# Unrolling the per-engine loops over mixer blocks and feed-forward blocks at build time

A Trainium2 kernel in raw Bass, reviewed for correctness before it was run.

## The reference

~~~python
import jax, jax.numpy as jnp
from jax import lax
import numpy as np
D_MODEL = 1024
BATCH = 1
SEQ = 2048
DEPTH = 1
MEM_LEN = 256
GLA_HEADS = 4
GLA_DK = D_MODEL // 16
GLA_DV = D_MODEL // 8
GLA_KW = GLA_HEADS * GLA_DK
GLA_WIDTH = GLA_HEADS * GLA_DV
GLA_GATE_RANK = 16
GLA_TAU = 16.0
GLA_CHUNK = 64
CONV_CH = D_MODEL // 4
CONV_WIDTH = 3
XA_HEADS = 4
XA_DH = D_MODEL // 16
XA_WIDTH = XA_HEADS * XA_DH
MIX_WIDTH = GLA_WIDTH + CONV_CH + XA_WIDTH
IN_SIZES = (GLA_KW, GLA_KW, GLA_WIDTH, GLA_WIDTH, GLA_GATE_RANK,
            CONV_CH, CONV_CH, CONV_CH, XA_WIDTH)
IN_COLS = sum(IN_SIZES)
D_FF = 4 * D_MODEL
LN_EPS = 1e-5
RMS_EPS = 1e-6
kernel_name = "hybrid_gla_shortconv_memxattn_deepnorm"
def layer_norm(x, g, b):
    xf = x.astype(jnp.float32)
    mu = jnp.mean(xf, axis=-1, keepdims=True)
    var = jnp.mean(jnp.square(xf - mu), axis=-1, keepdims=True)
    y = (xf - mu) * lax.rsqrt(var + LN_EPS)
    return (y * g.astype(jnp.float32) + b.astype(jnp.float32)).astype(x.dtype)
def rms_norm(x, g):
    xf = x.astype(jnp.float32)
    y = xf * lax.rsqrt(jnp.mean(jnp.square(xf), axis=-1, keepdims=True) + RMS_EPS)
    return y * g.astype(jnp.float32)
def gla_chunked(q, k, v, log_a):
    B, S, H, dk = q.shape
    dv = v.shape[-1]
    C = GLA_CHUNK
    N = S // C
    def to_chunks(t):
        return t.astype(jnp.float32).reshape(B, N, C, H, t.shape[-1]).transpose(1, 0, 3, 2, 4)
    qc, kc, vc, ac = to_chunks(q), to_chunks(k), to_chunks(v), to_chunks(log_a)
    causal = jnp.tril(jnp.ones((C, C), dtype=bool))
    def step(state, inp):
        q_, k_, v_, a_ = inp
        b = jnp.cumsum(a_, axis=2)
        o_inter = jnp.einsum('bhck,bhkv->bhcv', q_ * jnp.exp(b), state)
        diff = b[:, :, :, None, :] - b[:, :, None, :, :]
        decay = jnp.exp(jnp.where(causal[:, :, None], diff, -jnp.inf))
        scores = jnp.einsum('bhik,bhjk,bhijk->bhij', q_, k_, decay)
        o_intra = jnp.einsum('bhij,bhjv->bhiv', scores, v_)
        b_last = b[:, :, -1:, :]
        k_dec = k_ * jnp.exp(b_last - b)
        state = (jnp.exp(b_last[:, :, 0, :])[..., None] * state
                 + jnp.einsum('bhck,bhcv->bhkv', k_dec, v_))
        return state, o_inter + o_intra
    s0 = jnp.zeros((B, H, dk, dv), jnp.float32)
    _, o = lax.scan(step, s0, (qc, kc, vc, ac))
    return o.transpose(1, 0, 3, 2, 4).reshape(B, S, H, dv)
def causal_short_conv(u, w):
    width = w.shape[0]
    S = u.shape[1]
    up = jnp.pad(u, ((0, 0), (width - 1, 0), (0, 0)))
    return sum(up[:, i:i + S, :] * w[i] for i in range(width))
def memory_cross_attention(q, mk, mv):
    s = jnp.einsum('bshd,bmhd->bhsm', q, mk).astype(jnp.float32) * (q.shape[-1] ** -0.5)
    p = jax.nn.softmax(s, axis=-1).astype(mv.dtype)
    return jnp.einsum('bhsm,bmhd->bshd', p, mv)
def hybrid_mixer(h, mem, w_in, w_gate_up, b_gate, conv_w, gla_norm_g, w_mem_kv, w_out):
    B, S, _ = h.shape
    z = h @ w_in
    offsets = [int(o) for o in np.cumsum(IN_SIZES)[:-1]]
    q, k, v, g, a_low, c_b, c_c, c_h, xq = jnp.split(z, offsets, axis=-1)
    q = q.reshape(B, S, GLA_HEADS, GLA_DK) * (GLA_DK ** -0.5)
    k = k.reshape(B, S, GLA_HEADS, GLA_DK)
    v = v.reshape(B, S, GLA_HEADS, GLA_DV)
    log_a = jax.nn.log_sigmoid((a_low @ w_gate_up + b_gate).astype(jnp.float32)) / GLA_TAU
    log_a = log_a.reshape(B, S, GLA_HEADS, GLA_DK)
    o = gla_chunked(q, k, v, log_a)
    o = rms_norm(o, gla_norm_g).astype(h.dtype)
    y_gla = (o * jax.nn.silu(g.reshape(B, S, GLA_HEADS, GLA_DV))).reshape(B, S, GLA_WIDTH)
    y_conv = c_b * causal_short_conv(c_c * c_h, conv_w)
    M = mem.shape[1]
    mk, mv = jnp.split(mem @ w_mem_kv, 2, axis=-1)
    y_xa = memory_cross_attention(xq.reshape(B, S, XA_HEADS, XA_DH),
                                  mk.reshape(B, M, XA_HEADS, XA_DH),
                                  mv.reshape(B, M, XA_HEADS, XA_DH)).reshape(B, S, XA_WIDTH)
    return jnp.concatenate([y_gla, y_conv, y_xa], axis=-1) @ w_out
def setup_inputs(seed: int = 0) -> dict:
    key = jax.random.key(seed)
    ks = jax.random.split(key, 20)
    f32 = jnp.float32
    beta = (8.0 * DEPTH) ** -0.25
    def nrm(k, shape, scale):
        return jax.random.normal(k, shape, f32) * scale
    L = DEPTH
    return {
        "x": jax.random.normal(ks[0], (BATCH, SEQ, D_MODEL), f32),
        "mem": jax.random.normal(ks[1], (BATCH, MEM_LEN, D_MODEL), f32),
        "w_in": nrm(ks[2], (L, D_MODEL, IN_COLS), D_MODEL ** -0.5),
        "w_gate_up": nrm(ks[3], (L, GLA_GATE_RANK, GLA_KW), GLA_GATE_RANK ** -0.5),
        "b_gate": nrm(ks[4], (L, GLA_KW), 0.1),
        "conv_w": nrm(ks[5], (L, CONV_WIDTH, CONV_CH), CONV_WIDTH ** -0.5),
        "gla_norm_g": 1.0 + nrm(ks[6], (L, GLA_DV), 0.02),
        "w_mem_kv": nrm(ks[7], (L, D_MODEL, 2 * XA_WIDTH), D_MODEL ** -0.5),
        "w_out": nrm(ks[8], (L, MIX_WIDTH, D_MODEL), beta * MIX_WIDTH ** -0.5),
        "ln1_g": 1.0 + nrm(ks[9], (L, D_MODEL), 0.02),
        "ln1_b": nrm(ks[10], (L, D_MODEL), 0.02),
        "w_ff1": nrm(ks[11], (L, D_MODEL, D_FF), D_MODEL ** -0.5),
        "w_ff2": nrm(ks[12], (L, D_FF, D_MODEL), beta * D_FF ** -0.5),
        "ln2_g": 1.0 + nrm(ks[13], (L, D_MODEL), 0.02),
        "ln2_b": nrm(ks[14], (L, D_MODEL), 0.02),
    }
def reference(x, mem, w_in, w_gate_up, b_gate, conv_w, gla_norm_g, w_mem_kv, w_out,
              ln1_g, ln1_b, w_ff1, w_ff2, ln2_g, ln2_b):
    alpha = (2.0 * DEPTH) ** 0.25
    for l in range(DEPTH):
        mix = hybrid_mixer(x, mem, w_in[l], w_gate_up[l], b_gate[l], conv_w[l],
                           gla_norm_g[l], w_mem_kv[l], w_out[l])
        x = layer_norm(alpha * x + mix, ln1_g[l], ln1_b[l])
        ff = jnp.square(jax.nn.relu(x @ w_ff1[l])) @ w_ff2[l]
        x = layer_norm(alpha * x + ff, ln2_g[l], ln2_b[l])
    return x
_drawn_inputs = setup_inputs
def setup_inputs(seed=0):
    import zlib
    import numpy as np
    out = dict(_drawn_inputs(seed))
    spreads = {}
    factors = {'b_gate': 6.1,
     'gla_norm_g': 22.899,
     'ln1_g': 2.734,
     'ln1_b': 2.766,
     'ln2_g': 7.522,
     'ln2_b': 7.883,
     'mem': 3.957,
     'w_mem_kv': 3.886}
    for name, (base, spread) in spreads.items():
        noise = np.random.default_rng([zlib.crc32(name.encode()), seed]).standard_normal(out[name].shape)
        drawn = base * np.exp(spread * noise) if base else spread * noise
        out[name] = __import__('jax').numpy.asarray(drawn.astype(out[name].dtype))
    for name, factor in factors.items():
        out[name] = (out[name] * factor).astype(out[name].dtype)
    return out
~~~

## The kernel before

This version passed the check below.

Parts that the change does not touch are left out, as marked.

~~~python
from contextlib import ExitStack
import concourse.bass as bass
from concourse import mybir
F32 = mybir.dt.float32
F32R = mybir.dt.float32r
U8 = mybir.dt.uint8
ALU = mybir.AluOpType
ACT = mybir.ActivationFunctionType
AX_X = mybir.AxisListType.X
P = 128
BLK = 512
CH = 128
NCH = BLK // CH
LEVELS = [1, 2, 4, 8, 16, 32, 64]
DK, DV, HEADS = 64, 128, 4
RANK = 16
LN_EPS, RMS_EPS = 1e-5, 1e-6
ALPHA = 2.0 ** 0.25
TAU = 16.0
RAW = 2
RING = 4
J_OUT_A, J_XQ, J_Q, J_OUT_B, J_K, J_C0, J_H0, J_V = 0, 4, 6, 8, 12, 14, 15, 16
J_B0, J_G0, J_G1, J_C1, J_H1, J_B1, J_G2, J_G3 = range(20, 28)
GATE_TILE = [J_G0, J_G1, J_G2, J_G3]
SC_XT, SC_XA, SC_GLA, SC_USES = 0, 4, 12, 20
OB_XA, OB_GLA, OB_USES = 0, 4, 12
AUX_LOW, AUX_GATE, AUX_GLA, AUX_PAIR, AUX_USES = 0, 1, 3, 7, 17
ACT_STEPS_FIRST, ACT_STEPS = 12, 24
DVE_STEPS_FIRST, DVE_STEPS = 88, 100
K_ORDER = [3, 0, 2, 1]
K_READY = [2, 5, 6, 8]
Y_TILE = [6, 7, 4, 0, 1, 5, 2, 3]
# ... lines 33 to 40 left out
def hybrid_layer(nc, x, mem, w_in, w_gate_up, b_gate, conv_w, gla_norm_g, w_mem_kv, w_out,
                 ln1_g, ln1_b, w_ff1, w_ff2, ln2_g, ln2_b, normed, out):
    S, D = x.shape[1], x.shape[2]
    KT = D // P
    NBLK = S // BLK
    DFF = w_ff1.shape[2]
    M = mem.shape[1]
    HALF = S // 2
    NT = HALF // P
    NFB = DFF // (2 * P)
# ... lines 51 to 58 left out
    COL_Q, COL_V, COL_G = 0, 512, 1024
    COL_LOW = 1536
    COL_B, COL_C, COL_H, COL_XQ = 1552, 1808, 2064, 2320
    SLOT_COL = {J_Q: 0, J_Q + 1: 128, J_K: 256, J_K + 1: 384, J_XQ: COL_XQ, J_XQ + 1: COL_XQ + 128,
# ... lines 63 to 72 left out
    with ExitStack() as ctx:
        def sb(name, shape, dt=F32):
            return ctx.enter_context(nc.sbuf_tensor(name, shape, dt))
        def sem(name):
            return ctx.enter_context(nc.semaphore(name))
# ... lines 78 to 93 left out
        with ExitStack() as shared:
            def shared_sb(name, shape, dt=F32):
                return shared.enter_context(nc.sbuf_tensor(name, shape, dt))
# ... lines 97 to 152 left out
        main = [ctx.enter_context(nc.psum_tensor(f"main{i}", [P, 512], F32)) for i in range(RING)]
        sc = [ctx.enter_context(nc.psum_tensor(f"sc{i}", [P, 512], F32)) for i in range(2)]
        ob = ctx.enter_context(nc.psum_tensor("ob", [P, 512], F32))
        aux = ctx.enter_context(nc.psum_tensor("aux", [P, 512], F32))
# ... lines 157 to 204 left out
            return 7 * t - 1 + j // 4
        def raw_turn(t, j):
            if isinstance(t, int) and t == 0 and j < 8:
                return j // RAW
            return (4 // RAW) * (7 * t - 1) + j // RAW
        def following(t, j):
            if isinstance(t, int) and t == 0 and j < 8:
                return 0, j + 8
            return (t, j + 4) if j + 4 < 28 else (t + 1, j + 4 - 28)
        def level_view(tile, s):
            return tile.rearrange("p (n w) -> p n w", w=2 * s)
        class Steps:
            def __init__(self, eng, semaphore, base):
                self.eng, self.semaphore, self.base, self.count = eng, semaphore, base, 0
            def mark(self, ins):
                ins.then_inc(self.semaphore, 1)
                self.count += 1
            def settle(self):
                self.eng.wait_ge(self.semaphore, self.base + self.count)
        @block.sync
        def _(sp):
            def load(t, j, source):
                if not (isinstance(t, int) and slot_n(t, j) < RAW):
                    sp.wait_ge(lo_done, slot_n(t, j) - RAW + 1)
                shape = source.shape
                dst = raw[:, j % RAW, :].rearrange("p (k n) -> p k n", k=shape[1])
                sp.dma_start(dst, source).then_inc(raw_landed[j % RAW], 16)
            for i in range(4):
                src = wkv_v[:, :, P * i:P * i + P] if i < 2 else wkv_v[:, 4 * (i - 2):4 * (i - 2) + 4, 256:512]
                load(0, i, src)
            for j in range(J_XQ, 28):
                if not J_OUT_B <= j < J_OUT_B + 4:
                    load(0, j, slot_source(j))
            with sp.Fori(1, NBLK) as t:
                for j in range(28):
                    load(t, j, slot_source(j))
            for i in range(4):
                load(NBLK, i, slot_source(J_OUT_A + i))
            load(NBLK, 4, slot_source(J_OUT_B))
            load(NBLK, 5, slot_source(J_OUT_B + 1))
            mixer_blocks_over(sp)
            for j in range(4):
                sp.wait_ge(stored[j], 32)
            for i in range(2):
                for c in range(4 * i, 4 * i + 4):
                    sp.dma_start(ff.acc[0][:, c, :], normed[P * c:P * c + P, :]).then_inc(ff.n_landed[0][c], 16)
                load(NBLK, 6 + i, slot_source(J_OUT_B + 2 + i))
        @block.gpsimd
        def _(pool):
            pool.memset(ident[:, :], 0.0).then_inc(const_step, 1)
            pool.dma_start(rows[:, 2, :], mem[0, 0:P, :]).then_inc(mem_landed[0], 16)
            pool.wait_ge(const_step, 1)
            pool.affine_select(out=ident[:, :], in_=ident[:, :], compare_op=ALU.not_equal, fill=1.0, base=0,
                               pattern=[[-1, P]], channel_multiplier=1).then_inc(const_done, 1)
            pool.dma_start(rows[:, 3, :], mem[0, P:2 * P, :]).then_inc(mem_landed[1], 16)
            for j in range(2):
                pool.dma_start(rows[:, j, :], x_rows[P * j:P * j + P, :]).then_inc(x_landed[j], 16)
            pool.memset(ones[:, :], 1.0)
            pool.memset(eps_rms[:, :], RMS_EPS)
            pool.memset(eps_ln[:, :], LN_EPS).then_inc(const_done, 1)
            for dst, src in ((low_raw, win_v[:, :, COL_LOW:COL_LOW + RANK]),
                             (w_gate[0:RANK, :], w_gate_up[0]),
                             (w_gate[RANK:2 * RANK, :], w_gate_up[0]),
                             (gate_bias[:, :], b_gate[0].rearrange("(c p) -> p c", p=P)),
                             (rms_g[:, :], gla_norm_g[0].rearrange("(c p) -> p c", p=P))):
                with nc.allow_non_contiguous_dma(reason="a few short rows, once"):
                    pool.dma_start(dst, src).then_inc(small_landed, 16)
            for c in range(2):
                with nc.allow_non_contiguous_dma(reason="a few short rows, once"):
                    pool.dma_start(taps[:, c, :], conv_w[0, :, P * c:P * c + P].rearrange("w p -> p w")).then_inc(
                        small_landed, 16)
            for dst, src in ((ff.g1_col, ln1_g), (ff.b1_col, ln1_b)):
                with nc.allow_non_contiguous_dma(reason="one value a partition, once"):
                    pool.dma_start(dst[:, :], src[0].rearrange("(k p) -> p k", p=P)).then_inc(ff.col_landed, 16)
            pool.memset(mask_f, 1.0).then_inc(const_step, 1)
# ... lines 280 to 320 left out
                pool.nop(nofuse=True)
                pool.memset(q_lev[r, :, 0, :], 0.0).then_inc(high_ready, 1)
                pool.wait_ge(high_ready, 2 * t + hp + 1)
            def y_low(t, i):
                src = xy_raw[:, i, :] if i < 2 else y_raw[:, i % 2, :]
                pool.wait_ge(yhi_ready, 8 * t + i + 1)
                pool.nop(nofuse=True)
                pool.tensor_tensor(y_lo[:, Y_TILE[i], :], src, y_hi[:, Y_TILE[i], :].bitcast(F32), ALU.subtract
                                   ).then_inc(y_ready, 1)
            for j in range(4):
                transposed(0, j)
                load_rows(1, j, x_landed)
            decayed_high(0, 0)
            y_low(0, 0)
            y_low(0, 1)
            decayed_high(0, 1)
            for i in range(2, 8):
                y_low(0, i)
            def mixer_block(t, next_t, landed):
                for j in range(4):
                    transposed(t, j)
                    load_rows(t - 1, j, res_landed)
                decayed_high(t, 0)
                y_low(t, 0)
                y_low(t, 1)
                for j in range(4):
                    store_normed(t, j)
                for j in range(4):
                    pool.wait_ge(stored[j], 16 * t)
                    load_rows(next_t, j, landed)
                decayed_high(t, 1)
                for i in range(2, 8):
                    y_low(t, i)
            with pool.Fori(1, NBLK - 1) as t:
                mixer_block(t, t + 1, x_landed)
            mixer_block(NBLK - 1, NBLK - 1, res_landed)
            mixer_blocks_over(pool)
            pool_first_rows(pool, ff, ln1_g, ln1_b, ln2_g, ln2_b)
            for j in range(4):
                store_normed(NBLK, j)
            for j in range(4):
                pool.wait_ge(stored[j], 16 * NBLK)
            pool.wait_ge(main_done, 28 * NBLK + 4)
            for c in range(NT):
                pool.dma_start(ff.acc[1][:, c, :], normed[HALF + P * c:HALF + P * c + P, :]
                               ).then_inc(ff.n_landed[1][c], 16)
        @block.tensor
        def _(pe):
            three = three_products(pe)
            def transposes(u_sc, j):
                for b in range(2):
                    pe.wait_ge(sc_free[b], u_sc)
                    for k in range(4):
                        src = rows[:, j, P * (4 * b + k):P * (4 * b + k) + P]
                        ins = pe.transpose(sc[b][:, P * k:P * k + P], src, ident[:, :])
                    ins.then_inc(sc_done[b], 1)
            def column_quarter(t, j, q):
                if q == 0:
                    pe.wait_ge(lo_done, slot_n(t, j) + 1)
                    pe.wait_ge(main_free[j % 4], turn(t, j))
                hi = w_hi[:, j % RING, :].rearrange("p (k n) -> p k n", k=KT)
                lo = w_lo[:, j % RING, :].rearrange("p (k n) -> p k n", k=KT)
                for k in (2 * q, 2 * q + 1):
                    ins = three(main[j % 4][:, :], hi[:, k, :], lo[:, k, :], xT_hi[:, k, :], xT_lo[:, k, :],
                                k == 0, k == KT - 1)
                if q == 3:
                    ins.then_inc(main_done, 1)
# ... lines 388 to 555 left out
                    quarters(3)
                    attend(t, 1, c)
                quarters(1)
                mean_square(t, 1, 0)
                quarters(1)
                mean_square(t, 1, 1)
                assert done == 32
            pe.wait_ge(const_done, 1)
            for m in range(2):
                pe.wait_ge(mem_landed[m], 16)
                transposes(m, 2 + m)
            pe.wait_ge(sc_free[0], 2)
            pe.wait_ge(sc_free[1], 2)
            for i in range(2):
                pe.wait_ge(lo_done, i + 1)
                for k in range(KT):
                    hi = w_hi[:, i, P * k:P * k + P]
                    lo = w_lo[:, i, P * k:P * k + P]
                    ins = three(main[i][:, 0:M], hi, lo, xT_hi[:, k, 0:M], xT_lo[:, k, 0:M], k == 0, k == KT - 1)
                ins.then_inc(main_done, 1)
            for i in range(2):
                pe.wait_ge(lo_done, 3 + i)
                for m in range(2):
                    for k in range(4):
                        tok = slice(P * m, P * m + P)
                        ins = three(main[2 + m][:, 0:256], xT_hi[:, 4 * i + k, tok], xT_lo[:, 4 * i + k, tok],
                                    w_hi[:, 2 + i, 256 * k:256 * k + 256], w_lo[:, 2 + i, 256 * k:256 * k + 256],
                                    i == 0 and k == 0, i == 1 and k == 3)
                    if i == 1:
                        ins.then_inc(main_done, 1)
            pe.wait_ge(const_done, 2)
            pe.wait_ge(low_split, 1)
            mixer_block(0, False)
            with pe.Fori(1, NBLK) as t:
                mixer_block(t, True)
            pe.wait_ge(sc_free[0], SC_USES * NBLK + 2)
            pe.wait_ge(sc_free[1], SC_USES * NBLK + 2)
            pe.wait_ge(ob_free, OB_USES * NBLK)
            pe.wait_ge(aux_free, AUX_USES * NBLK)
            for piece in range(32):
                half, i, c = piece // 16, piece // 4 % 4, piece % 4
                if half == 0 and c == 0:
                    pe.wait_ge(y_ready, 8 * (NBLK - 1) + K_READY[i])
                row_piece(NBLK, 4 * half, i, c, y_hi, y_lo, 2 * K_ORDER[i])
                if 8 <= piece < 24:
                    transpose_rows(pe, ff, 0, piece - 8)
        def reuse(eng, t, j):
            if isinstance(t, int) and t == 0 and j < 16:
                if 4 <= j < 8:
                    eng.wait_ge(main_done, j - 3 if j < 6 else 4)
                elif j >= 12:
                    eng.wait_ge(main_done, slot_n(0, j - 8) + 1)
                return
            p = j - 4
            group = {0: 0, 8: 1, 16: 2}.get(p - p % 4)
            if isinstance(t, int) and t == NBLK and p >= 4:
                group = 1
            if p < 0 or group is None or p % 4 == 3:
                eng.wait_ge(main_done, slot_n(t, p) + 1)
            else:
                eng.wait_ge(row_used, 9 * t - 6 + 3 * group + p % 4 + 1)
        @block.scalar
        def _(act):
            def split(t, j):
                act.wait_ge(raw_landed[j % RAW], 16 * (raw_turn(t, j) + 1))
                reuse(act, t, j)
                act.activation(w_hi[:, j % RING, :], raw[:, j % RAW, :], ACT.Copy).then_inc(hi_done, 1)
# ... lines 623 to 816 left out
                copy_o(t, 1, 2)
                sigmoid(t, 2, steps)
                next_split(t, J_G2)
                copy_o(t, 1, 3)
                square(t, 1)
                inverse_rms(t, 1, 0)
                inverse_rms(t, 1, 1)
                y_part(t, 5)
                sigmoid(t, 3, steps)
                next_split(t, J_G3)
                y_part(t, 6)
                y_part(t, 7)
            nc.scalar.preload_act_table_set("natural_log_exp_and_others")
            split(0, 0)
            split(0, 1)
            for m in range(2):
                for b in range(2):
                    xT_part(0, m, b, m)
            split(0, 2)
            split(0, 3)
            act.wait_ge(small_landed, 16 * 7)
            act.activation(low[:, :, 0:RANK], low_raw, ACT.Copy).then_inc(low_hi_done, 1)
            for i in range(4):
                act.wait_ge(main_done, i + 1)
                if i < 2:
                    act.activation(mkT[:, i, :], main[i][:, 0:M], ACT.Copy).then_inc(main_free[i], 1)
                    split(0, 4 + i)
                else:
                    act.activation(mv[:, i - 2, :], main[i][:, 0:256], ACT.Copy).then_inc(main_free[i], 1)
            act.wait_ge(const_done, 2)
            steps = Steps(act, act_step, 0)
            mixer_block(0, False, steps)
            assert steps.count == ACT_STEPS_FIRST, steps.count
            with act.Fori(1, NBLK) as t:
                steps = Steps(act, act_step, ACT_STEPS_FIRST + ACT_STEPS * (t - 1))
                mixer_block(t, True, steps)
                assert steps.count == ACT_STEPS, steps.count
            steps = Steps(act, act_step, ACT_STEPS_FIRST + ACT_STEPS * (NBLK - 1))
            act.wait_ge(ff.col_landed, 32)
            split(NBLK, 4)
            for i in range(4):
                split(NBLK, 5 + i)
                for k in range(4):
                    x_high(act, ff, 0, 4 * i + k)
            for i in range(9, 12):
                split(NBLK, i)
            for c in range(4):
                normalise(NBLK, c, steps)
        @block.vector
        def _(dve):
            def split(t, j):
                dve.wait_ge(hi_done, slot_n(t, j) + 1)
                dve.tensor_tensor(w_lo[:, j % RING, :], raw[:, j % RAW, :], w_hi[:, j % RING, :].bitcast(F32),
                                  ALU.subtract).then_inc(lo_done, 1)
            def next_split(t, j):
                split(*following(t, j))
            def tile_done(t, j):
                dve.wait_ge(main_done, slot_n(t, j) + 1)
            def xT_part(n, b, j):
                dve.wait_ge(xt_hi_done, n + 1)
                dst = (slice(None), slice(4 * b, 4 * b + 4), slice(P * j, P * j + P))
                dve.tensor_tensor(xT_lo[dst], sc[b][:, :].rearrange("p (k n) -> p k n", k=4), xT_hi[dst].bitcast(F32),
                                  ALU.subtract).then_inc(sc_free[b], 1)
            def log_decays(t, hp, steps):
                dve.wait_ge(soft_ready, 2 * t + hp + 1)
                steps.mark(dve.scalar_tensor_tensor(out=gate[:, hp, :], in0=gate[:, hp, :], scalar=0.0,
                                                    in1=rr[:, hp, :], op0=ALU.min, op1=ALU.subtract))
# ... lines 884 to 1116 left out
                conv(t, 1, J_B1, steps)
                update_state(t, 1, 3)
                next_split(t, J_B1)
                silu(t, 2)
                next_split(t, J_G2)
                normalise_o(t, 1)
                gated(t, 2)
                silu(t, 3)
                gated(t, 3)
                next_split(t, J_G3)
            dve.memset(q_lev[:, :, 1, :], 0.0)
            dve.memset(k_lev[:, :, :], 0.0)
            dve.memset(state[:, :, :, :], 0.0)
            dve.memset(u[:, :, :], 0.0)
            for e in range(2):
                for h in range(2):
                    dve.memset(head_sum[64 * e:64 * e + 64, h:h + 1], float(e == h))
            split(0, 0)
            split(0, 1)
            for m in range(2):
                for b in range(2):
                    xT_part(2 * m + b, b, m)
            split(0, 2)
            split(0, 3)
            dve.wait_ge(low_hi_done, 1)
            dve.tensor_tensor(low[:, :, RANK:2 * RANK], low_raw, low[:, :, 0:RANK].bitcast(F32), ALU.subtract
                              ).then_inc(low_split, 1)
            split(0, 4)
            split(0, 5)
            dve.wait_ge(const_done, 2)
            steps = Steps(dve, dve_step, 0)
            mixer_block(0, False, steps)
            assert steps.count == DVE_STEPS_FIRST, steps.count
            with dve.Fori(1, NBLK) as t:
                steps = Steps(dve, dve_step, DVE_STEPS_FIRST + DVE_STEPS * (t - 1))
                mixer_block(t, True, steps)
                assert steps.count == DVE_STEPS, steps.count
            steps = Steps(dve, dve_step, DVE_STEPS_FIRST + DVE_STEPS * (NBLK - 1))
            split(NBLK, 4)
            for i in range(4):
                split(NBLK, 5 + i)
                for k in range(4):
                    if i == 1:
                        output_tile(NBLK, 0, 0, k)
                    x_low(dve, ff, 0, 4 * i + k)
            split(NBLK, 9)
            split(NBLK, 10)
            for c in range(4):
                output_tile(NBLK, 4, 1, c)
            split(NBLK, 11)
            for c in range(4):
                statistics(NBLK, 4, c, steps)
        feed_forward(nc, block, ff, w1_v, w2_rows, out_rows, KT, HALF, NT, NFB)
def transpose_rows(pe, ff, hf, i):
    group, k = i // 8, i % 8
    pe.wait_ge(ff.fm_free[i % 4], 4 * hf + i // 4)
    for c in range(4):
        if k == 0:
            pe.wait_ge(ff.n_landed[hf][4 * group + c], 16)
        ins = pe.transpose(ff.fm[i % 4][:, P * c:P * c + P], ff.acc[hf][:, 4 * group + c, P * k:P * k + P],
                           ff.ident[:, :])
    ins.then_inc(ff.fm_done, 1)
def transposes_before(hf, i):
    return 80 * hf + i
def x_high(act, ff, hf, i):
    group, k = i // 8, i % 8
    act.wait_ge(ff.fm_done, transposes_before(hf, i) + 1)
# ... lines 1184 to 1212 left out
def feed_forward(nc, block, ff, w1_v, w2_rows, out_rows, KT, HALF, NT, NFB):
# ... lines 1214 to 1218 left out
    raw_landed, hi_done, lo_done, fm_done = ff.raw_landed, ff.hi_done, ff.lo_done, ff.fm_done
    row_landed, init_done, x_lo_ready = ff.row_landed, ff.init_done, ff.x_lo_ready
    fo_done = sem("fo_done")
    fo_free = [sem(f"fo_free{i}") for i in range(4)]
    out_stored = [sem(f"out_stored{c}") for c in range(NT)]
    relu_ready, hraw_ready, h_hi_ready, h_lo_ready = (
        sem("relu_ready"), sem("hraw_ready"), sem("h_hi_ready"), sem("h_lo_ready"))
    stats_step, ln_stats, ln_step, ln_out = sem("f_stats_step"), sem("f_ln_stats"), sem("f_ln_step"), sem("f_ln_out")
    scale_step, out_ready = sem("scale_step"), sem("out_ready")
    tail_step, tail_ready, tail_stored = sem("tail_step"), sem("tail_ready"), sem("tail_stored")
    def slot_n(hf, fb, s):
        return ff.first_slot + 4 * NFB * hf + 4 * fb + s
    def fm_turn(hf, fb):
        return (4 + NFB) * hf + 4 + fb
    def fm_n(hf, fb, i):
        return 4 * fm_turn(hf, fb) + i
    def fo_n(hf, fb, i):
        return 16 * NFB * hf + 16 * fb + i
    def h_n(hf, fb, i):
        return 4 * NFB * hf + 4 * fb + i
    POOL_TAIL = 4
    @block.sync
    def _(sp):
        def load(hf, fb):
            for s in range(4):
                sp.wait_ge(lo_done, slot_n(hf, fb, s) - 1)
                if s < 2:
                    src = w1_v[:, :, bass.ds(2 * P * fb + P * s, P)]
                    dst = raw[:, s, :].rearrange("p (k n) -> p k n", k=KT)
                else:
                    src = w2_rows[bass.ds(2 * P * fb + P * (s - 2), P), :]
                    dst = raw[:, s - 2, :]
                sp.dma_start(dst, src).then_inc(raw_landed[s % 2], 16)
        with sp.Fori(0, NFB) as fb:
            load(0, fb)
        with sp.Fori(0, NFB) as fb:
            load(1, fb)
        for i, c in enumerate(range(POOL_TAIL, NT)):
            sp.wait_ge(tail_ready, i + 1)
            sp.dma_start(out_rows[HALF + P * c:HALF + P * c + P, :], acc[1][:, c, :]).then_inc(tail_stored, 16)
        sp.wait_ge(tail_stored, 16 * (NT - POOL_TAIL))
    @block.gpsimd
    def _(pool):
        init_rows(pool, ff, 1)
        for hf in range(2):
            for c in range(NT if hf == 0 else POOL_TAIL):
                pool.wait_ge(ln_out, NT * hf + c + 1)
                pool.tensor_tensor(acc[hf][:, c, :], acc[hf][:, c, :], g2_row[:, :], ALU.mult
                                   ).then_inc(scale_step, 1)
                pool.wait_ge(scale_step, NT * hf + c + 1)
                pool.tensor_tensor(acc[hf][:, c, :], acc[hf][:, c, :], b2_row[:, :], ALU.add
                                   ).then_inc(out_ready, 1)
                pool.wait_ge(out_ready, NT * hf + c + 1)
                pool.dma_start(out_rows[HALF * hf + P * c:HALF * hf + P * c + P, :], acc[hf][:, c, :]
                               ).then_inc(out_stored[c], 16)
        for c in range(NT):
            pool.wait_ge(out_stored[c], 32 if c < POOL_TAIL else 16)
    @block.tensor
    def _(pe):
        three = three_products(pe)
        def hidden(hf, fb):
            for i in range(4):
                f, sb_ = i % 2, i // 2
                if i < 2:
                    pe.wait_ge(lo_done, slot_n(hf, fb, f) + 1)
                pe.wait_ge(hraw_ready, h_n(hf, fb, 0))
                tok = slice(512 * sb_, 512 * sb_ + 512)
                for k in range(KT):
                    col = slice(P * k, P * k + P)
                    ins = three(fm[i][:, :], w_hi[:, f, col], w_lo[:, f, col], xT_hi[:, k, tok], xT_lo[:, k, tok],
                                k == 0, k == KT - 1)
                ins.then_inc(fm_done, 1)
        def project(hf, fb, i):
            c, d = i // 2, i % 2
            if i == 0:
                pe.wait_ge(lo_done, slot_n(hf, fb, 3) + 1)
            if i % 8 == 0:
                pe.wait_ge(h_lo_ready, h_n(hf, fb, 2 + i // 4))
            if isinstance(fb, int) and hf == 0 and fb == 0 and i < 4:
                pe.wait_ge(ff.main_free[i], ff.first_slot // 4)
            pe.wait_ge(fo_free[i % 4], 4 * NFB * hf + 4 * fb + i // 4)
            tok = slice(P * c, P * c + P)
            for f in range(2):
                ins = three(fo[i % 4][:, :], h_hi[:, f, tok], h_lo[:, f, tok],
                            w_hi[:, 2 + f, 512 * d:512 * d + 512], w_lo[:, 2 + f, 512 * d:512 * d + 512],
                            f == 0, f == 1)
            ins.then_inc(fo_done, 1)
        def both(hf, fb):
            hidden(hf, fb)
            for i in range(16):
                project(hf, fb, i)
        pe.wait_ge(x_lo_ready, 16)
        both(0, 0)
        with pe.Fori(1, NFB - 1) as fb:
            both(0, fb)
        hidden(0, NFB - 1)
        for i in range(16):
            project(0, NFB - 1, i)
            if i == 0:
                pe.wait_ge(hraw_ready, h_n(1, 0, 0))
            transpose_rows(pe, ff, 1, i)
        pe.wait_ge(x_lo_ready, 32)
        both(1, 0)
        with pe.Fori(1, NFB) as fb:
            both(1, fb)
    @block.scalar
    def _(act):
        def split(hf, fb, s):
            act.wait_ge(raw_landed[s % 2], 16 * (ff.first_slot // 2 + 2 * NFB * hf + 2 * fb + s // 2 + 1))
            if s < 2 and isinstance(fb, int) and fb == 0:
                act.wait_ge(fm_done, fm_n(0, NFB - 1, s + 3))
            elif s < 2:
                act.wait_ge(fm_done, fm_n(hf, fb - 1, s + 3))
            else:
                act.wait_ge(fo_done, fo_n(hf, fb, 0))
            act.activation(w_hi[:, s, :], raw[:, s % 2, :], ACT.Copy).then_inc(hi_done, 1)
        def hidden(hf, fb):
            for i in range(4):
                f, sb_ = i % 2, i // 2
                act.wait_ge(fm_done, fm_n(hf, fb, i) + 1)
                act.activation(relu[:, i % 2, :], fm[i][:, :], ACT.Relu).then_inc(relu_ready, 1)
                act.wait_ge(hraw_ready, h_n(hf, fb, i) + 1)
                act.activation(h_hi[:, f, 512 * sb_:512 * sb_ + 512], h_raw[:, i % 2, :], ACT.Copy
                               ).then_inc(h_hi_ready, 1)
        def normalise(hf, c):
            act.wait_ge(ln_stats, NT * hf + c + 1)
            act.activation(rstd[:, c:c + 1], mvar[:, c, 1:2], ACT.Ln, bias=eps_ln[:, :]).then_inc(ln_step, 1)
            act.wait_ge(ln_step, 3 * (NT * hf + c) + 1)
            act.activation(rstd[:, c:c + 1], rstd[:, c:c + 1], ACT.Exp, scale=-0.5).then_inc(ln_step, 1)
            act.wait_ge(ln_step, 3 * (NT * hf + c) + 2)
            act.activation(nmean[:, c:c + 1], nmean[:, c:c + 1], ACT.Copy, scale=rstd[:, c:c + 1]
                           ).then_inc(ln_step, 1)
            act.wait_ge(ln_step, 3 * (NT * hf + c) + 3)
            act.activation(acc[hf][:, c, :], acc[hf][:, c, :], ACT.Identity, scale=rstd[:, c:c + 1],
                           bias=nmean[:, c:c + 1]).then_inc(ln_out, 1)
        def block_but_last(hf, fb):
            if not (isinstance(fb, int) and hf == 0):
                split(hf, fb, 2)
                split(hf, fb, 3)
            hidden(hf, fb)
            split(hf, fb + 1, 0)
            split(hf, fb + 1, 1)
        for hf in range(2):
            block_but_last(hf, 0)
            if hf == 1:
                for c in range(NT):
                    normalise(0, c)
            with act.Fori(1, NFB - 1) as fb:
                block_but_last(hf, fb)
            split(hf, NFB - 1, 2)
            split(hf, NFB - 1, 3)
            hidden(hf, NFB - 1)
            if hf == 0:
                split(1, 0, 0)
                split(1, 0, 1)
                act.wait_ge(hraw_ready, h_n(1, 0, 0))
                for i in range(16):
                    x_high(act, ff, 1, i)
        for c in range(NT):
            normalise(1, c)
    @block.vector
    def _(dve):
        def split(hf, fb, s):
            dve.wait_ge(hi_done, slot_n(hf, fb, s) + 1)
            dve.tensor_tensor(w_lo[:, s, :], raw[:, s % 2, :], w_hi[:, s, :].bitcast(F32), ALU.subtract
                              ).then_inc(lo_done, 1)
        def hidden_tile(hf, fb, i):
            f, sb_ = i % 2, i // 2
            tok = slice(512 * sb_, 512 * sb_ + 512)
            dve.wait_ge(relu_ready, h_n(hf, fb, i) + 1)
            if not (isinstance(fb, int) and hf == 0 and fb == 0 and i < 2):
                dve.wait_ge(h_lo_ready, h_n(hf, fb, i) - 1)
            dve.scalar_tensor_tensor(out=h_raw[:, i % 2, :], in0=fm[i][:, :], scalar=0.0,
                                     in1=relu[:, i % 2, :], op0=ALU.max, op1=ALU.mult
                                     ).then_inc(hraw_ready, 1)
            dve.wait_ge(h_hi_ready, h_n(hf, fb, i) + 1)
            dve.tensor_tensor(h_lo[:, f, tok], h_raw[:, i % 2, :], h_hi[:, f, tok].bitcast(F32),
                              ALU.subtract).then_inc(h_lo_ready, 1)
        def add(hf, fb, i):
            c, d = i // 2, i % 2
            dve.wait_ge(fo_done, fo_n(hf, fb, i) + 1)
            if isinstance(fb, int) and fb == 0 and d == 0:
                dve.wait_ge(init_done, NT * hf + c + 1)
            dst = acc[hf][:, c, 512 * d:512 * d + 512]
            dve.tensor_tensor(dst, dst, fo[i % 4][:, :], ALU.add).then_inc(fo_free[i % 4], 1)
        def statistics(hf, c):
            for d in range(2):
                i = 2 * c + d
                dve.wait_ge(fo_free[i % 4], 4 * NFB * (hf + 1) - 4 + i // 4 + 1)
                dve.bn_stats(stats[:, c, d, :], acc[hf][:, c, 512 * d:512 * d + 512]).then_inc(stats_step, 1)
            dve.wait_ge(stats_step, 3 * (NT * hf + c) + 2)
            dve.bn_aggr(mvar[:, c, :], stats[:, c, :, :]).then_inc(stats_step, 1)
            dve.wait_ge(stats_step, 3 * (NT * hf + c) + 3)
            dve.tensor_scalar(nmean[:, c:c + 1], mvar[:, c, 0:1], -1.0, None, ALU.mult).then_inc(ln_stats, 1)
        def block_but_last(hf, fb):
            if not (isinstance(fb, int) and hf == 0):
                split(hf, fb, 2)
                split(hf, fb, 3)
            for i in range(4):
                hidden_tile(hf, fb, i)
                if hf == 1 and isinstance(fb, int):
                    statistics(0, 2 * i)
                    statistics(0, 2 * i + 1)
            for i in range(16):
                add(hf, fb, i)
                if i == 3:
                    split(hf, fb + 1, 0)
                if i == 5:
                    split(hf, fb + 1, 1)
        for hf in range(2):
            block_but_last(hf, 0)
            with dve.Fori(1, NFB - 1) as fb:
                block_but_last(hf, fb)
            split(hf, NFB - 1, 2)
            split(hf, NFB - 1, 3)
            for i in range(4):
                hidden_tile(hf, NFB - 1, i)
            if hf == 0:
                split(1, 0, 0)
                split(1, 0, 1)
                for i in range(16):
                    add(0, NFB - 1, i)
                    x_low(dve, ff, 1, i)
        for c in range(NT):
            add(1, NFB - 1, 2 * c)
            add(1, NFB - 1, 2 * c + 1)
            statistics(1, c)
        dve.wait_ge(row_landed, 16 * 4)
        for i, c in enumerate(range(POOL_TAIL, NT)):
            dve.wait_ge(ln_out, NT + c + 1)
            dve.tensor_tensor(acc[1][:, c, :], acc[1][:, c, :], g2_row[:, :], ALU.mult).then_inc(tail_step, 1)
            dve.wait_ge(tail_step, i + 1)
            dve.tensor_tensor(acc[1][:, c, :], acc[1][:, c, :], b2_row[:, :], ALU.add).then_inc(tail_ready, 1)
_INS = ["x", "mem", "w_in", "w_gate_up", "b_gate", "conv_w", "gla_norm_g", "w_mem_kv", "w_out",
        "ln1_g", "ln1_b", "w_ff1", "w_ff2", "ln2_g", "ln2_b"]
def kernel(**inputs):
    import numpy as _np
    import concourse.bacc as _bacc
    from concourse import mybir as _mybir
    from concourse.bass_utils import run_bass_kernel_spmd as _run
    nc = _bacc.Bacc("TRN2", target_bir_lowering=False, num_devices=1,
                    dynamic_dma_scratch_size=8192)
    arrays, args = {}, []
    for name in _INS:
        a = _np.ascontiguousarray(inputs[name])
        arrays[f"in_{name}_dram"] = a
        args.append(nc.dram_tensor(f"in_{name}_dram", a.shape, _mybir.dt.from_np(a.dtype), kind="ExternalInput").ap())
    B, S, D = inputs["x"].shape
    args.append(nc.dram_tensor("normed_dram", (S, D), _mybir.dt.float32, kind="Internal").ap())
    args.append(nc.dram_tensor("out_0_dram", (B, S, D), _mybir.dt.float32, kind="ExternalOutput").ap())
# ... lines 1469 to 1472 left out
~~~

## The change

Every hardware loop over the token blocks of the mixer and over the 256-column blocks of the feed-forward is replaced by a Python `range` loop, on all five engine queues. The trip counts are known at build time (NBLK = 4, NFB = 16), so each queue becomes straight-line code. Back edges and register arithmetic for semaphore targets and addresses disappear. The buffers, semaphore protocol and per-block bodies are kept as they were.

~~~diff
--- before.py
+++ after.py
@@ -234,9 +234,9 @@
                 load(0, i, src)
             for j in range(J_XQ, 28):
                 if not J_OUT_B <= j < J_OUT_B + 4:
                     load(0, j, slot_source(j))
-            with sp.Fori(1, NBLK) as t:
+            for t in range(1, NBLK):
                 for j in range(28):
                     load(t, j, slot_source(j))
             for i in range(4):
                 load(NBLK, i, slot_source(J_OUT_A + i))
@@ -350,9 +350,9 @@
                     load_rows(next_t, j, landed)
                 decayed_high(t, 1)
                 for i in range(2, 8):
                     y_low(t, i)
-            with pool.Fori(1, NBLK - 1) as t:
+            for t in range(1, NBLK - 1):
                 mixer_block(t, t + 1, x_landed)
             mixer_block(NBLK - 1, NBLK - 1, res_landed)
             mixer_blocks_over(pool)
             pool_first_rows(pool, ff, ln1_g, ln1_b, ln2_g, ln2_b)
@@ -585,9 +585,9 @@
                         ins.then_inc(main_done, 1)
             pe.wait_ge(const_done, 2)
             pe.wait_ge(low_split, 1)
             mixer_block(0, False)
-            with pe.Fori(1, NBLK) as t:
+            for t in range(1, NBLK):
                 mixer_block(t, True)
             pe.wait_ge(sc_free[0], SC_USES * NBLK + 2)
             pe.wait_ge(sc_free[1], SC_USES * NBLK + 2)
             pe.wait_ge(ob_free, OB_USES * NBLK)
@@ -846,9 +846,9 @@
             act.wait_ge(const_done, 2)
             steps = Steps(act, act_step, 0)
             mixer_block(0, False, steps)
             assert steps.count == ACT_STEPS_FIRST, steps.count
-            with act.Fori(1, NBLK) as t:
+            for t in range(1, NBLK):
                 steps = Steps(act, act_step, ACT_STEPS_FIRST + ACT_STEPS * (t - 1))
                 mixer_block(t, True, steps)
                 assert steps.count == ACT_STEPS, steps.count
             steps = Steps(act, act_step, ACT_STEPS_FIRST + ACT_STEPS * (NBLK - 1))
@@ -1146,9 +1146,9 @@
             dve.wait_ge(const_done, 2)
             steps = Steps(dve, dve_step, 0)
             mixer_block(0, False, steps)
             assert steps.count == DVE_STEPS_FIRST, steps.count
-            with dve.Fori(1, NBLK) as t:
+            for t in range(1, NBLK):
                 steps = Steps(dve, dve_step, DVE_STEPS_FIRST + DVE_STEPS * (t - 1))
                 mixer_block(t, True, steps)
                 assert steps.count == DVE_STEPS, steps.count
             steps = Steps(dve, dve_step, DVE_STEPS_FIRST + DVE_STEPS * (NBLK - 1))
@@ -1248,11 +1248,11 @@
                 else:
                     src = w2_rows[bass.ds(2 * P * fb + P * (s - 2), P), :]
                     dst = raw[:, s - 2, :]
                 sp.dma_start(dst, src).then_inc(raw_landed[s % 2], 16)
-        with sp.Fori(0, NFB) as fb:
+        for fb in range(0, NFB):
             load(0, fb)
-        with sp.Fori(0, NFB) as fb:
+        for fb in range(0, NFB):
             load(1, fb)
         for i, c in enumerate(range(POOL_TAIL, NT)):
             sp.wait_ge(tail_ready, i + 1)
             sp.dma_start(out_rows[HALF + P * c:HALF + P * c + P, :], acc[1][:, c, :]).then_inc(tail_stored, 16)
@@ -1308,9 +1308,9 @@
             for i in range(16):
                 project(hf, fb, i)
         pe.wait_ge(x_lo_ready, 16)
         both(0, 0)
-        with pe.Fori(1, NFB - 1) as fb:
+        for fb in range(1, NFB - 1):
             both(0, fb)
         hidden(0, NFB - 1)
         for i in range(16):
             project(0, NFB - 1, i)
@@ -1318,9 +1318,9 @@
                 pe.wait_ge(hraw_ready, h_n(1, 0, 0))
             transpose_rows(pe, ff, 1, i)
         pe.wait_ge(x_lo_ready, 32)
         both(1, 0)
-        with pe.Fori(1, NFB) as fb:
+        for fb in range(1, NFB):
             both(1, fb)
     @block.scalar
     def _(act):
         def split(hf, fb, s):
@@ -1362,9 +1362,9 @@
             block_but_last(hf, 0)
             if hf == 1:
                 for c in range(NT):
                     normalise(0, c)
-            with act.Fori(1, NFB - 1) as fb:
+            for fb in range(1, NFB - 1):
                 block_but_last(hf, fb)
             split(hf, NFB - 1, 2)
             split(hf, NFB - 1, 3)
             hidden(hf, NFB - 1)
@@ -1426,9 +1426,9 @@
                 if i == 5:
                     split(hf, fb + 1, 1)
         for hf in range(2):
             block_but_last(hf, 0)
-            with dve.Fori(1, NFB - 1) as fb:
+            for fb in range(1, NFB - 1):
                 block_but_last(hf, fb)
             split(hf, NFB - 1, 2)
             split(hf, NFB - 1, 3)
             for i in range(4):
~~~

## The check

The check is the build for the chip, then a run in the instruction-level simulator with its race detector on. The run must end, and the outputs must be finite and agree with the reference within bounds. The ways it can end:

A. it passes
B. a data race: two accesses to the same memory (SBUF, PSUM or DRAM) that nothing orders, a PSUM bank conflict among them
C. a semaphore race: a wait that different increments can meet, or an increment or clear that is not ordered with a wait and can change what the wait sees
D. deadlock or hang: instructions wait on each other for ever, whether the build finds the cycle, the simulator stops, or the run times out
E. NaN or inf turns up in an output or on the way
F. wrong values: finite, but they differ from the reference by more than the check allows
G. a read of memory that was never written or still holds another tile's data, or an access out of bounds
H. the build refuses the kernel: no space, an operand or instruction that the hardware rules do not allow, or a check of the builder such as low-precision accumulation
I. the chip stops the program with an error

## The review, before the run

**What the change alters.** No body is edited, but `t` and `fb` are now Python integers on every trip. Each `isinstance(..., int)` test therefore has to be read again. Inside the old loops these tests were false.

**Tests that also compare the value: safe.**
- `raw_turn` and `following` need `t == 0`. `reuse` needs `t == 0` or `t == NBLK`. The unrolled `t` is 1 to 3; for slots 0 to 3 `following` also passes `t + 1` = 4 on to `reuse`, whose `t == NBLK` test then fails on `p >= 4`.
- The SP mixer load tests `slot_n(t, j) < RAW`, which is false for t ≥ 1.
- ACT's feed-forward `split` needs `fb == 0`. So do `project`, `hidden_tile` and `add`.
- `bass.ds(2 * P * fb + P * s, P)` takes a plain integer without trouble.
- The mixer's first/later distinction is passed as `False`/`True`, and the `steps.count` asserts check the visible totals. Several mixer helpers are not shown, so a little doubt stays there.

**Tests on the type alone: not safe.** ACT and DVE `block_but_last` both contain:

`if not (isinstance(fb, int) and hf == 0): split(hf, fb, 2); split(hf, fb, 3)`

"An int" used to mean "the peeled block 0". For hf 0 that block's four slots are split in the mixer tail by `split(NBLK, 8)` to `split(NBLK, 11)`. Now fb = 1 to 14 also match, so both engines skip the w2 halves of those blocks.

**Counting `lo_done`.** The visible formulas put `first_slot` at 28·4 − 4 + 8 = 116.
- After block 0's slots it is 120.
- DVE's `split(0, 1, 0)` and `split(0, 1, 1)` inside `block_but_last(0, 0)` bring it to 122.
- In trip fb = 1 the next two increments are skipped.

Each queue then goes as follows:
- **PE:** `hidden(0, 1)` needs at most 122 and runs. `project(0, 1, 0)` waits on `lo_done` for `slot_n(0, 1, 3) + 1` = 116 + 7 + 1 = 124, and stops.
- **SP:** `load(0, 1)` issues all four transfers, the last needing 122. `load(0, 2)` at s = 0 needs 124 − 1 = 123, and stops.
- **ACT:** it finishes `hidden(0, 1)`. `split(0, 2, 0)` then waits on `raw_landed[0]` for 16·(58 + 4 + 1) = 1008. Only 62 even-slot loads were issued, giving 992, so it stops.
- **DVE:** it finishes the four hidden tiles. `add(0, 1, 0)` waits on `fo_done` for 17, and PE has produced 16, so it stops.
- **GpSimd:** after `init_rows` it waits on `ln_out`, which ACT never reaches.

PE and SP wait for DVE's splits. ACT waits for SP, DVE waits for PE, and no other line raises `lo_done`. The queues cannot move.

**A second fault behind it.** DVE has `if hf == 1 and isinstance(fb, int):` around `statistics(0, ...)`. Unrolled, this would repeat the first half's statistics on all 15 trips. That would over-count `stats_step` and `ln_stats`, and rewrite `mvar` and `nmean`. Those would be races and wrong values, but hf 1 is never reached.

**Could something be reported before the stall?**
- Raw slot reuse: SP overwrites `raw` only after `lo_done` covers the earlier user.
- `h_hi`/`h_lo` overwrite: DVE's adds of block 0 wait for all 16 `fo_done` before `hidden_tile(0, 1, 0)`, and ACT's copy follows `hraw_ready`.
- PSUM `fm`: PE waits `hraw_ready >= h_n(hf, fb, 0)`, so all four readers of the block before are done.
- `relu`: ACT's earlier `hraw_ready` waits cover the previous reads.
- No arithmetic, shape or dtype differs, and no SBUF or PSUM allocation grows.

The skipped splits remove accesses and do not expose a new unordered one. No stale `w_hi`/`w_lo` is consumed, because PE's wait blocks it.

**Least trusted place:** the type-only guard in `block_but_last`, on ACT and DVE alike.

Chances: A 0.02, B 0.03, C 0.01, D 0.90, E 0.005, F 0.015, G 0.005, H 0.01, I 0.005.

Forecast: D

## The result

The version deadlocked.

~~~text
DeadlockException: Deadlock detected!
simulate(): machine quiescent with 17 timeline(s) still parked — deadlock:
  core 0 I-16596: parked on SemWait { wait: SyncWait { sync_type: semaphore, id: 100, ant_name: Some("raw_landed0"), wait_mode: sem_ge_imm, wait_value: Some(1008), wait_reg: None }, receive_overhead_ns: 4 }
  core 0 I-17649: parked on SemWait { wait: SyncWait { sync_type: semaphore, id: 186, ant_name: Some("fo_done"), wait_mode: sem_ge_imm, wait_value: Some(17), wait_reg: None }, receive_overhead_ns: 7 }
  core 0 I-17651: parked on DeviceAcquire { device: Engine { engine: DVE, component: WAIT_STAGE }, role: OTHER, parts: DeviceParts { mask: 65535, mode: 0 } }
  core 0 I-17653: parked on DeviceAcquire { device: Engine { engine: DVE, component: WAIT_STAGE }, role: OTHER, parts: DeviceParts { mask: 65535, mode: 0 } }
  core 0 I-17655: parked on DeviceAcquire { device: Engine { engine: DVE, component: WAIT_STAGE }, role: OTHER, parts: DeviceParts { mask: 65535, mode: 0 } }
  core 0 I-17657: parked on DeviceAcquire { device: Engine { engine: DVE, component: WAIT_STAGE }, role: OTHER, parts: DeviceParts { mask: 65535, mode: 0 } }
  core 0 I-17659: parked on DeviceAcquire { device: Engine { engine: DVE, component: WAIT_STAGE }, role: OTHER, parts: DeviceParts { mask: 65535, mode: 0 } }
  core 0 I-17661: parked on DeviceAcquire { device: Engine { engine: DVE, component: WAIT_STAGE }, role: OTHER, parts: DeviceParts { mask: 65535, mode: 0 } }
  core 0 I-17663: parked on DeviceAcquire { device: Engine { engine: DVE, component: WAIT_STAGE }, role: OTHER, parts: DeviceParts { mask: 65535, mode: 0 } }
  core 0 I-17665: parked on DeviceAcquire { device: Engine { engine: DVE, component: WAIT_STAGE }, role: OTHER, parts: DeviceParts { mask: 65535, mode: 0 } }
  core 0 I-17673: parked on DeviceAcquire { device: Engine { engine: DVE, component: ISSUE_QUEUE }, role: OTHER, parts: DeviceParts { mask: 65535, mode: 0 } }
  core 0 I-9144: parked on SemWait { wait: SyncWait { sync_type: semaphore, id: 103, ant_name: Some("lo_done"), wait_mode: sem_ge_imm, wait_value: Some(123), wait_reg: None }, receive_overhead_ns: 0 }
  core 0 I-9395: parked on SemWait { wait: SyncWait { sync_type: semaphore, id: 175, ant_name: Some("fm_done"), wait_mode: sem_ge_imm, wait_value: Some(88), wait_reg: None }, receive_overhead_ns: 8 }
  core 0 I-9842: parked on SemWait { wait: SyncWait { sync_type: semaphore, id: 103, ant_name: Some("lo_done"), wait_mode: sem_ge_imm, wait_value: Some(124), wait_reg: None }, recei
~~~

## The repair

A later version passed the same check. Against the failing version:

~~~diff
--- before.py
+++ after.py
@@ -1346,19 +1346,19 @@
             act.wait_ge(ln_step, 3 * (NT * hf + c) + 1)
             act.activation(rstd[:, c:c + 1], rstd[:, c:c + 1], ACT.Exp, scale=-0.5).then_inc(ln_step, 1)
             act.wait_ge(ln_step, 3 * (NT * hf + c) + 2)
             act.activation(nmean[:, c:c + 1], nmean[:, c:c + 1], ACT.Copy, scale=rstd[:, c:c + 1]
                            ).then_inc(ln_step, 1)
             act.wait_ge(ln_step, 3 * (NT * hf + c) + 3)
             act.activation(acc[hf][:, c, :], acc[hf][:, c, :], ACT.Identity, scale=rstd[:, c:c + 1],
                            bias=nmean[:, c:c + 1]).then_inc(ln_out, 1)
         def block_but_last(hf, fb):
-            if not (isinstance(fb, int) and hf == 0):
+            if not (fb == 0 and hf == 0):
                 split(hf, fb, 2)
                 split(hf, fb, 3)
             hidden(hf, fb)
             split(hf, fb + 1, 0)
             split(hf, fb + 1, 1)
         for hf in range(2):
             block_but_last(hf, 0)
             if hf == 1:
                 for c in range(NT):
@@ -1405,24 +1405,24 @@
             for d in range(2):
                 i = 2 * c + d
                 dve.wait_ge(fo_free[i % 4], 4 * NFB * (hf + 1) - 4 + i // 4 + 1)
                 dve.bn_stats(stats[:, c, d, :], acc[hf][:, c, 512 * d:512 * d + 512]).then_inc(stats_step, 1)
             dve.wait_ge(stats_step, 3 * (NT * hf + c) + 2)
             dve.bn_aggr(mvar[:, c, :], stats[:, c, :, :]).then_inc(stats_step, 1)
             dve.wait_ge(stats_step, 3 * (NT * hf + c) + 3)
             dve.tensor_scalar(nmean[:, c:c + 1], mvar[:, c, 0:1], -1.0, None, ALU.mult).then_inc(ln_stats, 1)
         def block_but_last(hf, fb):
-            if not (isinstance(fb, int) and hf == 0):
+            if not (fb == 0 and hf == 0):
                 split(hf, fb, 2)
                 split(hf, fb, 3)
             for i in range(4):
                 hidden_tile(hf, fb, i)
-                if hf == 1 and isinstance(fb, int):
+                if hf == 1 and fb == 0:
                     statistics(0, 2 * i)
                     statistics(0, 2 * i + 1)
             for i in range(16):
                 add(hf, fb, i)
                 if i == 3:
                     split(hf, fb + 1, 0)
                 if i == 5:
                     split(hf, fb + 1, 1)
         for hf in range(2):
~~~

## Which parts matter

Each of these was run through the same check:

- only the part of the repair at lines 1355 to 1355 (from `if not (isinstance(fb, int) and hf == 0):`) of the failing version: deadlocked, as before
- only the part of the repair at lines 1414 to 1414 (from `if not (isinstance(fb, int) and hf == 0):`) of the failing version: deadlocked, as before
- only the part of the repair at lines 1419 to 1419 (from `if hf == 1 and isinstance(fb, int):`) of the failing version: deadlocked, as before
- the repair without its part at lines 1355 to 1355 (from `if not (isinstance(fb, int) and hf == 0):`) of the failing version: deadlocked, as before
- the repair without its part at lines 1414 to 1414 (from `if not (isinstance(fb, int) and hf == 0):`) of the failing version: deadlocked, as before
- the repair without its part at lines 1419 to 1419 (from `if hf == 1 and isinstance(fb, int):`) of the failing version: failed with a data race ("RaceCondition: Single-core race (core 0) / READ(acc0) without proper synchronization with prior op WRITE(acc0) which is Pool instruction #228, but this READ is only synchronized with Pool instructions through #226. / Prior Instruction I-9437 :  PL TensorTensor wait:S[scale_step]>=1 out=[dt.float32@acc0_set:[[8192, 128], [1, 1024]]] in=[dt.float32@acc0_set:[[8192, 128], [1, 1024]], dt.float32@b2_row_set:[[1024, 128], [1, 1024]]] op=AluOpType.add  update:S[out_ready]++1")

## Why

**The fault.** Unrolling changed the type of `fb`, and three guards used the type as a stand-in for "the peeled block 0", two of them behind this deadlock. ACT and DVE `block_but_last` both say `if not (isinstance(fb, int) and hf == 0):`. Under `Fori`, that skipped slots 2 and 3 only for the peeled block, whose slots the mixer tail splits. With `range`, fb = 1 to 14 of half 0 skip them too. The first damage is at fb = 1.

**The numbers.**
- `first_slot` is 116. Its definition is among the lines left out, but the visible `raw_turn` formula and the mixer tail's `split(NBLK, 8)` give it, and it agrees with the printed waits. Block 0's four slots bring `lo_done` to 120.
- In `block_but_last(0, 0)`, DVE's `split(hf, fb + 1, 0)` and `split(hf, fb + 1, 1)` bring it to 122.
- The increments to 123 and 124 should come at the head of `block_but_last(0, 1)`. They are skipped.

**Where each queue stops, in code order.**
- PE finishes `hidden(0, 1)`. `project(0, 1, 0)` then waits for `lo_done` at 116 + 7 + 1 = 124.
- DVE passes its four hidden tiles. `add(0, 1, 0)` then waits for `fo_done` at 17, which only PE's `project(0, 1, 0)` supplies. DVE's next `lo_done` increment, `split(0, 2, 0)`, stands after `add(0, 1, 3)`, so it is behind this wait. PE and DVE hold each other.
- SP's `load(0, 2)` at s = 0 waits for `lo_done` at 124 − 1 = 123.
- ACT's `split(0, 2, 0)` waits for `raw_landed[0]` at 16·63 = 1008. SP's blocked load is what would raise it.

All four values appear in the message. The `fm_done` wait for 88 is very probably Pool's, since its instruction number lies between SP's and PE's. It equals `transposes_before(1, 8)`, while `fm_done` stands at 24. Pool is a victim outside the cycle. The `DeviceAcquire` entries are later DVE instructions queued behind the `fo_done` wait.

**The repair.** `fb == 0` restores the old meaning under unrolling.
- ACT and DVE must both be changed. `hi_done` comes from ACT's split and `lo_done` from DVE's, and DVE's split waits on `hi_done`. Either line alone still deadlocks, and the repair without either still deadlocks.
- `if hf == 1 and fb == 0:` has no part in the deadlock, but it is needed. With the other two in place and this one left out, the run ends in a race on `acc0`.

**The race.** With the old test, `statistics(0, ...)` runs on fb = 0 to 14 of half 1 instead of once. Its waits on `fo_free` and `stats_step` are met from the first pass, so none of them orders a repeated `bn_stats` after Pool's work. The Pool write named waits `scale_step>=1`, which by the formula is the `b2_row` add of half 0, tile 0. The message as printed does not name the reader. Only this guard separates that run from the passing one, so the repeated `bn_stats` is the natural reading.

**A cure.** The repair restores the missing splits and removes the extra statistics; it weakens no wait. The unrolled mixer loops, the SP and PE loops, and the guards that also test `t == 0` or `fb == 0` stay in the passing version and have nothing to do with the failure.

**Not settled.** The message is cut off before all 17 timelines are printed. The parked waits of the partial runs are not shown. Whether the third guard alone would also give wrong values is not shown, because that run stopped at the race.

## On a chip

The deadlock would hang a chip as well, because DVE's next increment of `lo_done` past 122 stands behind its wait for `fo_done` at 17, and PE supplies that only after `lo_done` reaches 124. The Trainium skill, "Debugging Trainium Hangs", lists unsatisfiable semaphore waits as a cause of kernel hangs, ending in a timeout. This rests on the code's counts and that page; no chip run is shown.

## The review in hindsight

The review was right in cause and letter. The deciding step was to sort the guards into those that also compare a value and those that test the type alone, and then to count `lo_done`: 122 against PE's 124 and SP's 123. Its predicted values 124, 123, 1008 and 17 all appear in the message.

It also found the third guard and correctly placed it behind the deadlock. The run without that part of the repair did end in a race.

One small slip: `statistics(0, ...)` runs on 15 trips, which is 14 repeats and not a repeat "on all 15 trips". The review also put GpSimd at `ln_out` after `init_rows`, while the message points to an `fm_done` wait of 88. The body of `init_rows` is among the lines left out, and the difference does not touch the cycle.

## What to carry to other kernels

When a hardware loop is turned into a Python loop, search every body it calls for `isinstance(..., int)` and similar tests of whether the index is symbolic. A test that also requires a value of the index keeps its result on trips that do not meet that value, so check it against the trip range; a test of the type alone becomes true on every trip. Recount each semaphore over the first unrolled trip on both the producing and the consuming queue, since a skipped increment on one can stop several. Do not stop at the first such guard: here three had to change, and leaving out the third exposed a race that the deadlock had hidden.
